# A change to a kernel

A Trainium2 kernel in raw Bass. Each change is traced through the code before it is run; then its result is given, and at the end why.

## The inputs

From the reference program:

~~~python
D_MODEL = 2048
BATCH = 1
SEQ = 256
DEPTH = 1
DEC_BATCH = 8
DEC_SEQ = 1
PAST_LEN = 2048
PAGE_SIZE = 128
N_META = 16
GLA_HEADS = 4
GLA_DK = 128
GLA_DV = 256
GLA_RANK = 16
GLA_TAU = 16.0
GLA_CHUNK = 64
SWA_HEADS = 16
SWA_KV_HEADS = 4
SWA_GROUP = SWA_HEADS // SWA_KV_HEADS
SWA_HD = 64
WINDOW = 128
D_FF = 5632
EPS = 1e-6
GLA_QK = GLA_HEADS * GLA_DK
GLA_V = GLA_HEADS * GLA_DV
SWA_Q = SWA_HEADS * SWA_HD
SWA_KV = SWA_KV_HEADS * SWA_HD
SPLITS = (GLA_QK, GLA_QK, GLA_V, GLA_V, GLA_RANK, SWA_Q, SWA_KV, SWA_KV, D_MODEL, D_MODEL)
IN_PROJ = 2 * GLA_QK + 2 * GLA_V + GLA_RANK + SWA_Q + 2 * SWA_KV + 2 * D_MODEL
kernel_name = "hybrid_gla_swa_macaron_meta_step"
F32 = jnp.float32
_drawn_inputs = setup_inputs
def setup_inputs(seed: int = 0) -> dict:
    key = jax.random.key(seed)
    ks = jax.random.split(key, 32)
    WB = min(WINDOW, PAST_LEN)
    def nrm(k, shape, scale):
        return jax.random.normal(k, shape, F32) * scale
    def gain(k, shape):
        return 1.0 + 0.02 * jax.random.normal(k, shape, F32)
    return {
        "x_prompt": nrm(ks[0], (BATCH, SEQ, D_MODEL), 1.0),
        "x_sample": nrm(ks[1], (DEC_BATCH, DEC_SEQ, D_MODEL), 1.0),
        "cache_meta_k": nrm(ks[2], (DEPTH, DEC_BATCH, N_META, SWA_KV_HEADS, SWA_HD), 1.0),
        "cache_meta_v": nrm(ks[3], (DEPTH, DEC_BATCH, N_META, SWA_KV_HEADS, SWA_HD), 1.0),
        "cache_win_k": nrm(ks[4], (DEPTH, DEC_BATCH, WB, SWA_KV_HEADS, SWA_HD), 1.0),
        "cache_win_v": nrm(ks[5], (DEPTH, DEC_BATCH, WB, SWA_KV_HEADS, SWA_HD), 1.0),
        "state_gla": nrm(ks[6], (DEPTH, DEC_BATCH, GLA_HEADS, GLA_DK, GLA_DV), 1.0),
        "meta_tokens": nrm(ks[7], (N_META, D_MODEL), 1.0),
        "ffn1_norm": gain(ks[8], (DEPTH, D_MODEL)),
        "ffn1_w_in": nrm(ks[9], (DEPTH, D_MODEL, 2 * D_FF), D_MODEL ** -0.5),
        "ffn1_w_out": nrm(ks[10], (DEPTH, D_FF, D_MODEL), D_FF ** -0.5),
        "mix_norm": gain(ks[11], (DEPTH, D_MODEL)),
        "w_in": nrm(ks[12], (DEPTH, D_MODEL, IN_PROJ), D_MODEL ** -0.5),
        "gla_a_up": nrm(ks[13], (DEPTH, GLA_RANK, GLA_QK), GLA_RANK ** -0.5),
        "gla_a_bias": nrm(ks[14], (DEPTH, GLA_QK), 0.1),
        "gla_out_norm": gain(ks[15], (DEPTH, GLA_V)),
        "w_gla_o": nrm(ks[16], (DEPTH, GLA_V, D_MODEL), GLA_V ** -0.5),
        "swa_sinks": nrm(ks[17], (DEPTH, SWA_HEADS), 0.5),
        "w_swa_o": nrm(ks[18], (DEPTH, SWA_Q, D_MODEL), SWA_Q ** -0.5),
        "gate_bias": nrm(ks[19], (DEPTH, 2 * D_MODEL), 0.1),
        "w_out": nrm(ks[20], (DEPTH, D_MODEL, D_MODEL), D_MODEL ** -0.5),
        "ffn2_norm": gain(ks[21], (DEPTH, D_MODEL)),
        "ffn2_w_in": nrm(ks[22], (DEPTH, D_MODEL, 2 * D_FF), D_MODEL ** -0.5),
        "ffn2_w_out": nrm(ks[23], (DEPTH, D_FF, D_MODEL), D_FF ** -0.5),
        "final_norm": gain(ks[24], (D_MODEL,)),
    }
def setup_inputs(seed=0):
    import zlib
    import numpy as np
    out = dict(_drawn_inputs(seed))
    spreads = {}
    factors = {'ffn1_norm': 4.987,
     'gla_out_norm': 59.653,
     'swa_sinks': 64.0,
     'gate_bias': 4.288,
     'ffn2_norm': 21.479,
     'final_norm': 22.479,
     'cache_meta_k': 5.456,
     'cache_meta_v': 4.177,
     'w_swa_o': 3.311}
    for name, (base, spread) in spreads.items():
        noise = np.random.default_rng([zlib.crc32(name.encode()), seed]).standard_normal(out[name].shape)
        drawn = base * np.exp(spread * noise) if base else spread * noise
        out[name] = __import__('jax').numpy.asarray(drawn.astype(out[name].dtype))
    for name, factor in factors.items():
        out[name] = (out[name] * factor).astype(out[name].dtype)
    return out
~~~

## The kernel

This version passes the check below. Parts that the changes do not touch are left out, as marked.

~~~python
from contextlib import ExitStack
import numpy as np
import concourse.bass as bass
from concourse import mybir
ALU = mybir.AluOpType
ACT = mybir.ActivationFunctionType
AX = mybir.AxisListType
F32 = mybir.dt.float32
F32R = mybir.dt.float32r
P = 128
D = 2048
DFF = 5632
KD = D // P
FT = DFF // P
CH = 4
FC = FT // CH
NP_, NS, NM = 256, 8, 16
TR = NP_ + NS
TA = TR + NM
M0 = TR
GH, DK, DV, RANK = 4, 128, 256, 16
# ... lines 22 to 25 left out
NH, HD, WIN = 16, 64, 128
# ... lines 27 to 29 left out
FFN_PAIRS = CH * (FC + KD // 2)
# ... lines 31 to 40 left out
N_PAIRS = FFN2 + FFN_PAIRS
GQ, GK, GV, SQ, SK, SV, KDUP = 0, 4, 8, 16, 24, 26, 28
def build_layer(nc, t):
    ctx = ExitStack()
    with ctx:
        def sb(name, shape, dt=F32):
            return ctx.enter_context(nc.sbuf_tensor(name, shape, dt))
        def sem(name):
            return ctx.enter_context(nc.semaphore(name))
# ... lines 50 to 60 left out
        hT = sb("hT", [P, KD, TA])
        proj = sb("proj", [P, 32, TA])
        rstd = sb("rstd", [P, TA])
# ... lines 64 to 67 left out
        ones = sb("ones", [P, P])
        ident = sb("ident", [P, P])
        gains = sb("gains", [P, 4, KD])
# ... lines 71 to 80 left out
        eps = sb("eps", [P, 1])
        warm = sb("warm", [P, 1])
# ... lines 83 to 93 left out
        acc, sq, std = (at(TA * i, TA) for i in range(5, 8))
        acc2, sq2 = act_a, b_n
# ... lines 96 to 107 left out
        pT_more = [proj[:, 12:14].rearrange("p a t -> p (a t)")[:, 0:512], proj[:, KDUP:KDUP + 2].rearrange("p a t -> p (a t)")[:, 0:512]]
        vm_sparse = proj[:, 9, 0:256].rearrange("p (f j g m) -> p f j g m", f=2, j=4, g=2)
# ... lines 110 to 128 left out
        v_win = proj[:, SK:SK + NS, 0:256]
        v_meta_s = at(512, 256)
        spl, mnz, scan_keep = proj[:, 0:GH, :], proj[:, GH:2 * GH, :], proj[:, 2 * GH, :]
        mask_f = proj[:, 9:12, 0:256]
        a_smp = bc[:, :, NP_:TR]
        km_decay, tab = hT[:, 0:GH, M0:TA], hT[:, GH:2 * GH, M0:TA]
        to_end, before, to_half, half_before, total = tab[:, :, 0:4], tab[:, :, 4:8], tab[:, :, 8:10], tab[:, :, 12:14], tab[:, :, 10:11]
# ... lines 136 to 139 left out
        S_meta, S = at(2112, GH, DV), at(3136, GH, DV)
        oT = proj[:, 8:16, 0:TR]
        SLOT = (1, 0, 2)
        S0 = R[:, 2112:2112 + 3 * GH * DV].rearrange("p (n h v) -> p n h v", n=3, h=GH)
        osq = [proj[:, 0:4, 0:TR], at(5216, 4, TR)]
# ... lines 145 to 150 stand in the diff
        merged, merged_b = proj[:, 0:8, 0:TR], at(0, 8, TR)
        bank = [ctx.enter_context(nc.psum_tensor(f"bank{i}", [P, 512], F32)) for i in range(8)]
        raw_loaded = [sem("raw_loaded0"), sem("raw_loaded1")]
        hi_split, lo_split = sem("hi_split"), sem("lo_split")
        slab_done, bank_free = sem("slab_done"), sem("bank_free")
        gains_loaded = sem("gains_loaded")
        x_loaded = [sem(f"x_loaded{i}") for i in range(4)]
        consts_loaded, tables_loaded = sem("consts_loaded"), sem("tables_loaded")
        eps_set, acc_zero, sq_done, acc_done = sem("eps_set"), sem("acc_zero"), sem("sq_done"), sem("acc_done")
        sq2_done, acc2_done = sem("sq2_done"), sem("acc2_done")
        xhi_done, xlo_done = sem("xhi_done"), sem("xlo_done")
        sumsq_done, std_done, rstd_done = sem("sumsq_done"), sem("std_done"), sem("rstd_done")
        sig_done, acta_done, s_done, shi_done, slo_done = (
            sem(n) for n in ("sig_done", "acta_done", "s_done", "shi_done", "slo_done"))
        gahi_done, galo_done, gad_done, gadT_done = (
            sem(n) for n in ("gahi_done", "galo_done", "gad_done", "gadT_done"))
        kv_out, kdup_done, vtr_done, vtok_done = (sem(n) for n in ("kv_out", "kdup_done", "vtr_done", "vtok_done"))
        scores_done, sc_done, soft_step, exp_done = (
            sem(n) for n in ("scores_done", "sc_done", "soft_step", "exp_done"))
        p_ready, ptr_done, pT_done, so_done, sohi_done, solo_done = (
            sem(n) for n in ("p_ready", "ptr_done", "pT_done", "so_done", "sohi_done", "solo_done"))
        meta_set = sem("meta_set")
        mtr_done, pm_done, sparse_zero, sparse_done, pm_zero = (
            sem(n) for n in ("mtr_done", "pm_done", "sparse_zero", "sparse_done", "pm_zero"))
        kwin_loaded, kmeta_loaded, vwin_loaded, vlast_loaded, vrow_loaded, vmeta_loaded, knew_done, qpad_done = (
            sem(n) for n in ("kwin_loaded", "kmeta_loaded", "vwin_loaded", "vlast_loaded", "vrow_loaded", "vmeta_loaded", "knew_done", "qpad_done"))
        swa_pe, swa_act, swa_dve, wink_out, winv_out = (sem(n) for n in ("swa_pe", "swa_act", "swa_dve", "wink_out", "winv_out"))
        scan_loaded, bias_loaded = sem("scan_loaded"), sem("bias_loaded")
        z_done, prep_act, prep_dve, tab_done, sml_done = (
            sem(n) for n in ("z_done", "prep_act", "prep_dve", "tab_done", "sml_done"))
        aup_zero, mask_step, masks_done = sem("aup_zero"), sem("mask_step"), sem("masks_done")
        own_step, pad_zero = sem("own_step"), sem("pad_zero")
        km_done, kq_diff, kq_exp, kq_mul, lev_pe, att_done = (
            sem(n) for n in ("km_done", "kq_diff", "kq_exp", "kq_mul", "lev_pe", "att_done"))
        meta_tr, meta_tok, smeta_pe, smeta_done, vt_pe, vt_done, kt_pe, kt_done, sfin_pe, sfin_done, o_pe, o_out = (
            sem(n) for n in ("meta_tr", "meta_tok", "smeta_pe", "smeta_done", "vt_pe", "vt_done", "kt_pe", "kt_done",
                             "sfin_pe", "sfin_done", "o_pe", "o_out"))
        state_out, nv_tr, nv_zero, nv_hi, nv_lo = (
            sem(n) for n in ("state_out", "nv_tr", "nv_zero", "nv_hi", "nv_lo"))
        s0_loaded = [sem(f"s0_loaded{i}") for i in range(3)]
        s0_stored = [sem(f"s0_stored{i}") for i in range(3)]
        rhi_done, rlo_done, r_sum = sem("rhi_done"), sem("rlo_done"), sem("r_sum")
        n_pick, n_vbc, n_decay, n_state, n_o, n_oT = (
            sem(n) for n in ("n_pick", "n_vbc", "n_decay", "n_state", "n_o", "n_oT"))
        r_sig, siga_done = sem("r_sig"), sem("siga_done")
        r_done = sem("r_done")
        on_sq, on_add, on_sum, on_std, on_rs, on_w, on_g, ohi_done, olo_done = (
# ... lines 198 to 204 stand in the diff
            return src, (slice(64 * jp, 64 * jp + 64), slice(8 + 2 * g, 10 + 2 * g), slice(blk * WIN, blk * WIN + WIN))
        def decode_out(gp, jp, dst):
            d = dst[64 * jp:64 * jp + 64, 8:16, NP_:TR].rearrange("p (g a j) b -> p a b g j", g=2, a=2)[:, gp]
            s = bank[2][64 * gp:64 * gp + 64, 0:2 * (P + 8)].rearrange("p (g x) -> p g x", g=2)[:, :, 0:P].rearrange(
# ... lines 209 to 212 left out
        def cast(a, like):
            return a.broadcast_to(list(like.shape))
        def half_slab(a):
            return a.rearrange("p (x c) -> p x c", x=2)
        b_tok, k_T, q_T = bc[:, :, 0:NP_], proj[:, GK:GK + GH, 0:NP_], proj[:, GQ:GQ + GH, 0:NP_]
# ... lines 218 to 225 left out
        def diffs(dve, lev):
            out = kq[KQ_OF[lev]]
            if lev <= L64:
# ... lines 229 to 231 left out
                dve.tensor_tensor(o, cast(mid, o), halves_of(b_tok, B, 0), ALU.subtract).then_inc(kq_diff, 1)
                if lev < L64:
                    o = halves_of(out, B, 1)
                    dve.tensor_tensor(o, halves_of(b_tok, B, 1), cast(mid, o), ALU.subtract).then_inc(kq_diff, 1)
            elif lev == L128:
                o, b = (a.rearrange("p h (n c) -> p h n c", n=NB) for a in (out, b_tok))
                dve.tensor_tensor(o[:, :, 0:2], cast(to_half.unsqueeze(3), o[:, :, 0:2]), b[:, :, 0:2],
                                   ALU.subtract).then_inc(kq_diff, 1)
                dve.tensor_tensor(o[:, :, 2:4], b[:, :, 2:4], cast(half_before.unsqueeze(3), o[:, :, 2:4]),
                                   ALU.add).then_inc(kq_diff, 1)
            else:
                o, b = (a.rearrange("p h (n c) -> p h n c", n=NB) for a in (out, b_tok))
                if lev == END:
                    dve.tensor_tensor(o, cast(to_end.unsqueeze(3), o), b, ALU.subtract).then_inc(kq_diff, 1)
                else:
                    dve.tensor_tensor(o, b, cast(before.unsqueeze(3), o), ALU.add).then_inc(kq_diff, 1)
        def decays(act, lev):
            out = kq[KQ_OF[lev]]
            act.wait_ge(kq_diff, DIFFS[lev])
            if lev == L64:
                act.activation(halves_of(out, CP, 0), halves_of(out, CP, 0), ACT.Exp, scale=1.0 / TAU).then_inc(kq_exp, 1)
                act.activation(halves_of(out, CP, 1), halves_of(b_tok, CP, 1), ACT.Exp, scale=1.0 / TAU).then_inc(kq_exp, 1)
            else:
                act.activation(out, out, ACT.Exp, scale=1.0 / TAU).then_inc(kq_exp, 1)
# ... lines 256 to 283 left out
        def place(dve, lev):
            dve.wait_ge(lev_pe, lev + 1)
            for tt in range(2):
                src = bank[BANKS[lev][tt]][:].rearrange("p (h t) -> p h t", h=GH)
                dst = att[tt][:, :, 0:P]
                if lev == D_:
                    dve.tensor_tensor(dst, src, cast(ident[:].unsqueeze(1), dst), ALU.mult).then_inc(att_done, 1)
                else:
                    dve.wait_ge(att_done, ATTS[lev - 1])
                    dve.copy_predicated(dst, cast(masks[:, lev - L1].unsqueeze(1), dst), src).then_inc(att_done, 1)
# ... lines 294 to 297 left out
        def _(sp):
            def load_slab(src, half, b, kt, first=False):
                if not first:
                    sp.wait_ge(lo_split, 2 * half + b - 1)
                sp.dma_start(raw[:, b, 0:kt * P], src).then_inc(raw_loaded[b], 16)
            def load_pairs(w, half0, pairs, kt, i0=0):
                with sp.Fori(i0, pairs) as i:
                    for b in range(2):
                        load_slab(w[bass.ds(i, 1), b], half0 + i, b, kt)
            def load_tokens(q):
                sp.dma_start(hT[:, 4 * q:4 * q + 4, :], t["xT"][:, 4 * q:4 * q + 4, :]).then_inc(x_loaded[q], 16)
            sp.dma_start(gains[:], t["gains"]).then_inc(gains_loaded, 16)
# ... lines 310 to 314 left out
            for dst, name in ((ones, "c_ones"), (ident, "c_ident"), (gbias, "gbias"),
# ... lines 316 to 318 left out
                if name == "a_up":
                    sp.wait_ge(aup_zero, 1)
                sp.dma_start(dst[:] if name != "a_up" else dst, t[name]).then_inc(consts_loaded, 16)
            sp.dma_start(a_up[RANK:2 * RANK], t["a_up"]).then_inc(consts_loaded, 16)
            sp.dma_start(sinks[:], t["sinks"].partition_broadcast(P)).then_inc(consts_loaded, 16)
            sp.dma_start(ga_raw, t["w_ga"]).then_inc(tables_loaded, 16)
            sp.dma_start(scan_keep, t["c_scan"]).then_inc(scan_loaded, 16)
            def ffn(w_in, w_out, half0, first=False):
                for c in range(CH):
                    h = half0 + c * (FC + KD // 2)
# ... lines 329 to 331 left out
            sp.dma_start(dist[:, 0:P], t["c_dist1"][:, 0:P]).then_inc(tables_loaded, 16)
            sp.dma_start(dist[:, P:P + NM], t["c_dist1"][:, 2 * P:]).then_inc(tables_loaded, 16)
            sp.dma_start(dist0, t["c_dist0"]).then_inc(tables_loaded, 16)
# ... lines 335 to 338 left out
            sp.wait_ge(so_done, 4)
            sp.wait_ge(kv_out, 32)
            sp.wait_ge(knew_done, 1)
            sp.dma_start(v_win[VROWS:WIN - 1], t["v_cache"][VROWS:WIN - 1]).then_inc(vlast_loaded, 16)
# ... lines 343 to 345 left out
            load_pairs(t["w_merge"][0:6], GATE_B, 6, KD)
            for n in range(4):
                load_slab(t["w_merge"][12 + n:13 + n, 0], GATE_B2 + n // 2, n % 2, KD)
            load_pairs(t["w_merge"][6:12], MERGE1, 6, KD)
            for n in range(4):
# ... lines 351 to 363 stand in the diff
            sp.wait_ge(state_out, 16)
            for b in range(3):
                sp.wait_ge(s0_stored[b], 16 * len(range(b, NS, 3)))
        @block.gpsimd
        def _(pool):
            pool.memset(eps[:], EPS).then_inc(eps_set, 1)
            pool.memset(a_up, 0.0).then_inc(aup_zero, 1)
            def zero_acc(r):
                if r:
                    pool.wait_ge(sumsq_done, r)
                pool.memset(acc, 0.0).then_inc(acc_zero, 1)
                pool.wait_ge(acc_zero, r + 1)
            def add_square(h, n_sq, T, tiles=1):
                pool.tensor_tensor(sq[:, 0:T], h, h, ALU.mult).then_inc(sq_done, 1)
                pool.wait_ge(sq_done, n_sq)
                pool.tensor_tensor(acc[:, 0:T], acc[:, 0:T], sq[:, 0:T], ALU.add).then_inc(acc_done, tiles)
            zero_acc(0)
            for m in range(0, KD, 2):
                pool.wait_ge(x_loaded[m // 4], 16)
# ... lines 383 to 392 stand in the diff
            def make_mask(i):
                B = 1 << i
                f = mask_f[:, i % 3, 0:P]
                second = f.rearrange("p (n x c) -> p n x c", x=2, c=B)[:, :, 1, :]
                n = P // (2 * B)
# ... lines 398 to 411 left out
            residual_squares(1, SWA_IN - KD // 2, TA)
            pool.wait_ge(prep_dve, 9)
            pool.memset(proj[:, 9, 0:256], 0.0).then_inc(sparse_zero, 1)
            pool.memset(p_meta, 0.0).then_inc(pm_zero, 1)
            pool.wait_ge(bank_free, 2 * GLA_IN)
            pool.dma_start(t["kvT"][:, :, 0:WIN], proj[:, SK:SK + 4, NP_ - WIN:NP_]).then_inc(kv_out, 16)
            pool.dma_start(t["kvT"][:, :, WIN:], proj[:, SK:SK + 4, M0:TA]).then_inc(kv_out, 16)
# ... lines 419 to 460 left out
            for j in range(8):
                if j >= 4:
                    pool.wait_ge(on_g, j - 3)
                pool.tensor_tensor(rsum[:, j % 4], y3_hi[:, j].bitcast(F32), y3_lo[:, j].bitcast(F32),
                                   ALU.add).then_inc(r_sum, 1)
                pool.wait_ge(r_sum, j + 1)
# ... lines 467 to 481 stand in the diff
                act.wait_ge(raw_loaded[b], 16 * (half + 1))
                if not first:
                    act.wait_ge(slab_done, 2 * half + b - 1)
                act.activation(w_hi[:, b, 0:kt * P], raw[:, b, 0:kt * P], ACT.Copy).then_inc(hi_split, 1)
# ... lines 486 to 493 stand in the diff
            def ffn(half0, f0, s_hi, T, r, r_next=None, x_next=None, kt_after=KD):
                for c in range(CH):
                    h0 = half0 + c * (FC + KD // 2)
                    def inner(i, kt_next, last_inner=False, first=False):
                        half, f = h0 + i, f0 + c * FC + i
                        split_hi(half + 1, 0, kt_next)
                        if first:
                            root(r, T)
                        act.wait_ge(bank_free, 2 * half + 1)
# ... lines 503 to 506 left out
                        act.activation(s_hi[:, bass.ds(i, 1), 0:T], s32[:, 0:T], ACT.Copy).then_inc(shi_done, 1)
# ... lines 508 to 511 left out
                    with act.Fori(1 if c == 0 else 0, FC - 1) as i:
                        inner(i, KD)
                    inner(FC - 1, FC, last_inner=True)
                    h1 = h0 + FC
                    last = c == CH - 1
                    def outer(i, kt_next, split=True):
                        for b in range(2):
                            tile_first = isinstance(i, int)
                            if split and not tile_first:
                                split_hi(h1 + i + 1, b, kt_next)
# ... lines 522 to 527 stand in the diff
                        outer(i, FC)
                    outer(KD // 2 - 1, kt_after, split=h1 + KD // 2 < N_PAIRS)
            act.wait_ge(gains_loaded, 16)
            for m in range(KD):
                act.wait_ge(x_loaded[m // 4], 16)
# ... lines 533 to 539 left out
            act.activation(ga_hi, ga_w, ACT.Copy).then_inc(gahi_done, 1)
            act.activation(ga_rest, ga_zero, ACT.Copy).then_inc(gahi_done, 1)
            root(1, TA)
            for n in range(12):
# ... lines 544 to 548 left out
                if n == 3:
                    act.wait_ge(prep_act, 4)
                    act.activation(spl, spl, ACT.Exp, scale=-1.0).then_inc(prep_act, 1)
                    act.wait_ge(prep_act, 5)
                    act.activation(spl, spl, ACT.Ln, bias=1.0).then_inc(prep_act, 1)
                if n == 7:
                    act.wait_ge(prep_dve, 9)
                    act.wait_ge(tab_done, 13)
                    act.activation(km_decay, km_decay, ACT.Exp, scale=1.0 / TAU).then_inc(sml_done, 1)
                    act.activation(a_smp, a_smp, ACT.Exp, scale=1.0 / TAU).then_inc(sml_done, 1)
                    act.activation(total, to_end[:, :, 0:1], ACT.Exp, scale=1.0 / TAU).then_inc(sml_done, 1)
            act.wait_ge(bank_free, 2 * GLA_IN)
            for a in range(2):
                for b in range(2):
                    src, dst = proj[64 * a:64 * a + 64, SK:SK + 2], proj[64 * b:64 * b + 64, KDUP + a:KDUP + 4:2, :]
                    act.activation(dst[:, :, META], src[:, :, M0:TA], ACT.Copy).then_inc(kdup_done, 1)
                    for kc in range(2):
                        act.activation(dst[:, :, CHUNK[kc]], src[:, :, kc * P:kc * P + P], ACT.Copy).then_inc(kdup_done, 1)
            act.wait_ge(sparse_zero, 1)
            for g in range(2):
                src = proj[64 * g:64 * g + 64, SV:SV + 2, M0:TA]
                for f in range(2):
                    dst = vm_sparse[64 * g:64 * g + 64, f, :, g]
                    act.activation(dst, cast(src[:, f:f + 1], dst), ACT.Copy).then_inc(sparse_done, 1)
# ... lines 573 to 579 left out
            def move_meta(u):
                if u % 2:
# ... lines 582 to 586 left out
                    for j in range(4):
                        rows = slice(32 * j, 32 * j + 32)
                        act.activation(p_meta[rows, j], bank[META_BANK[u // 2]][rows, 0:P], ACT.Copy).then_inc(pm_done, 1)
            def move_pT(u):
# ... lines 591 to 593 left out
                for kc in range(u // 2 % 2 + 1):
                    act.activation(pT_of(u, kc), bank[6 + kc][:], ACT.Copy).then_inc(pT_done, 1)
# ... lines 596 to 645 left out
            for e in range(24):
# ... lines 647 to 708 left out
                if e == 13:
# ... lines 710 to 713 left out
                    act.activation(v_split.rearrange("p (a b) -> p a b", a=8),
                                   ones[:].unsqueeze(1).broadcast_to([P, 8, P]), ACT.Copy,
                                   scale=0.0).then_inc(nv_zero, 1)
# ... lines 717 to 737 left out
            for u in range(NS):
# ... lines 739 to 742 left out
                for h in range(GH):
                    act.activation(S0[:, SLOT[u % 3], h], S0[:, SLOT[u % 3], h], ACT.Copy, scale=a_smp[:, h, u:u + 1]).then_inc(n_decay, 1)
                if u:
                    act.wait_ge(n_o, u)
                    act.activation(oT[:, :, NP_ + u - 1], bank[3][:, 0:8], ACT.Copy).then_inc(n_oT, 1)
                split_hi(half + 1, b, KD)
                act.wait_ge(bank_free, 2 * half + b + 1)
                gate_b(8 + u)
            act.wait_ge(n_o, NS)
            act.activation(oT[:, :, NP_ + NS - 1], bank[3][:, 0:8], ACT.Copy).then_inc(n_oT, 1)
# ... lines 753 to 756 left out
            for h in range(GH):
                half, b = GATE_B + 4 + h // 2, h % 2
                split_hi(half + 1, b, KD)
                if h == 0:
                    act.wait_ge(s0_stored[2], 16 * 2)
                    for g in range(GH):
                        act.wait_ge(on_sum, g + 1)
                        act.activation(ostd[:, g], bank[2 + g][:, 0:TR], ACT.Sqrt, bias=eps[:, 0:1],
                                       scale=1.0 / DV).then_inc(on_std, 1)
                if h:
                    for q in range(2 * h - 2, 2 * h):
                        act.wait_ge(on_g, q + 1)
                        act.activation(y3_hi[:, q], ow[:, q % 4], ACT.Copy).then_inc(ohi_done, 1)
                act.wait_ge(bank_free, 2 * half + b + 1)
                gate_b(4 + h)
            for n in range(4):
                half, b = GATE_B2 + n // 2, n % 2
                split_hi(half + 1, b, KD)
                if n == 0:
                    for q in range(2 * GH - 2, 2 * GH):
                        act.wait_ge(on_g, q + 1)
                        act.activation(y3_hi[:, q], ow[:, q % 4], ACT.Copy).then_inc(ohi_done, 1)
                act.wait_ge(bank_free, 2 * half + b + 1)
                act.activation(gate_last[n], gate_last[n], ACT.Sigmoid, bias=gbias[:, 1, n:n + 1]).then_inc(sigb_done, 1)
            with act.Fori(0, 6) as i:
                for b in range(2):
                    split_hi(MERGE1 + i + 1, b, KD)
            def merged_hi(k0, k1, n):
                act.wait_ge(merged_done, n)
                m = merged[:, k0:k1] if k0 < 8 else merged_b[:, k0 - 8:k1 - 8]
                act.activation(x_hi[:, k0:k1, 0:TR], m, ACT.Copy).then_inc(mhi_done, 1)
# ... lines 788 to 796 left out
            with act.Fori(0, KD // 2 - 1) as i:
                for b in range(2):
                    split_hi(W_OUT + i + 1, b, KD)
                    act.wait_ge(bank_free, 2 * (W_OUT + i) + b + 1)
                    tile_hi(2, bass.ds(2 * i + b, 1), y3_hi, TR)
            for b in range(2):
                act.wait_ge(bank_free, 2 * FFN2 - 1 + b)
# ... lines 804 to 810 stand in the diff
                dve.wait_ge(hi_split, 2 * half + b + 1)
                dve.tensor_tensor(w_lo[:, b, 0:kt * P], raw[:, b, 0:kt * P], w_hi[:, b, 0:kt * P].bitcast(F32),
                                  ALU.subtract).then_inc(lo_split, 1)
            def tile_lo(r, m, x, T, n):
                dve.wait_ge(xhi_done, n)
                dve.scalar_tensor_tensor(x[1][:, m, 0:T], hT[:, m, 0:T], gains[:, r, m],
                                         x[0][:, m, 0:T].bitcast(F32), ALU.mult, ALU.subtract).then_inc(xlo_done, 1)
            def inverse(r, T):
                dve.wait_ge(std_done, r + 1)
                dve.reciprocal(rstd[:, 0:T], std[:, 0:T]).then_inc(rstd_done, 1)
                dve.wait_ge(rstd_done, r + 1)
            def ffn(half0, f0, s_hi, s_lo, T, r, r_next=None, x_next=None, kt_after=KD):
                for c in range(CH):
                    h0 = half0 + c * (FC + KD // 2)
                    def inner(i, kt_next, last_inner=False, first=False):
                        half, f = h0 + i, f0 + c * FC + i
                        if first:
                            split_lo(half + 1, 0, kt_next)
                            inverse(r, T)
                        dve.wait_ge(slab_done, 2 * half + 1)
                        dve.tensor_tensor(a_n[:, 0:T], bank[0][:, 0:T], rstd[:, 0:T], ALU.mult).then_inc(bank_free, 1)
# ... lines 832 to 836 left out
                        dve.tensor_tensor(b_n[:, 0:T], bank[1][:, 0:T], rstd[:, 0:T], ALU.mult).then_inc(bank_free, 1)
                        dve.wait_ge(bank_free, 2 * half + 2)
# ... lines 839 to 843 left out
                        dve.tensor_tensor(s_lo[:, bass.ds(i, 1), 0:T], s32[:, 0:T],
                                          s_hi[:, bass.ds(i, 1), 0:T].bitcast(F32), ALU.subtract).then_inc(slo_done, 1)
# ... lines 846 to 849 left out
                    with dve.Fori(1 if c == 0 else 0, FC - 1) as i:
                        inner(i, KD)
                    inner(FC - 1, FC, last_inner=True)
                    h1 = h0 + FC
                    last = c == CH - 1
                    def outer(i, kt_next, split=True):
                        for b in range(2):
                            n, m = 2 * (h1 + i) + b, bass.ds(2 * i + b, 1)
                            dve.wait_ge(slab_done, n + 1)
                            dve.scalar_tensor_tensor(hT[:, m, 0:T], bank[b][:, 0:T], 0.5, hT[:, m, 0:T],
                                                     ALU.mult, ALU.add).then_inc(bank_free, 1)
                            tile_first = isinstance(i, int)
                            if split and not tile_first:
# ... lines 863 to 868 stand in the diff
                        outer(i, FC)
                    outer(KD // 2 - 1, kt_after, split=h1 + KD // 2 < N_PAIRS)
            dve.wait_ge(gains_loaded, 16)
            for m in range(KD):
                tile_lo(0, slice(m, m + 1), (x_hi, x_lo), TA, m + 1)
# ... lines 874 to 876 left out
            dve.tensor_tensor(acc2, hT[:, 1], hT[:, 1], ALU.mult).then_inc(acc2_done, 1)
            for n in range(1, KD // 2):
                dve.tensor_tensor(sq2, hT[:, 2 * n + 1], hT[:, 2 * n + 1], ALU.mult).then_inc(sq2_done, 1)
                dve.wait_ge(sq2_done, n)
                dve.wait_ge(acc2_done, n)
                dve.tensor_tensor(acc2, acc2, sq2, ALU.add).then_inc(acc2_done, 1)
# ... lines 883 to 887 left out
            inverse(1, TA)
            def project(half, b, dst, scale, T, split=True):
                dve.wait_ge(slab_done, 2 * half + b + 1)
                dve.scalar_tensor_tensor(dst, bank[b][:, 0:T], scale, rstd[:, 0:T], ALU.mult, ALU.mult).then_inc(bank_free, 1)
                if split:
                    split_lo(half + 1, b, KD)
            def decay_tables():
# ... lines 895 to 905 left out
                dve.tensor_tensor(km_decay, cast(bc[:, :, TA - 1:TA], km_decay), bc[:, :, M0:TA],
# ... lines 907 to 912 left out
            for i in range(6):
                for b in range(2):
                    T, scale = (TR, HD ** -0.5) if i < 4 else (TA, 1.0)
                    n = 2 * i + b
                    project(SWA_IN + i, b, proj[:, SQ + n, 0:T], scale, T)
                    if n == 0:
                        dve.wait_ge(gad_done, 1)
                        dve.tensor_tensor(gadT, bank[6][:, 0:TA], rstd[:], ALU.mult).then_inc(gadT_done, 1)
# ... lines 921 to 972 left out
            for u in range(8):
                T, scale = (TR, DK ** -0.5) if u < 2 else (TA, 1.0)
# ... lines 975 to 1129 left out
            for h in range(GH):
# ... lines 1131 to 1137 left out
                if h == 1:
                    dve.wait_ge(s0_stored[0], 16 * 3)
                    dve.wait_ge(s0_stored[1], 16 * 3)
                    for g in range(GH):
                        dve.wait_ge(on_std, g + 1)
                        dve.reciprocal(ors[:, g], ostd[:, g]).then_inc(on_rs, 1)
# ... lines 1144 to 1146 left out
                dve.tensor_tensor(merged[:, 4 + h], bank[b][:, 0:TR], rstd[:, 0:TR], ALU.mult).then_inc(bank_free, 1)
# ... lines 1148 to 1152 left out
            for n in range(4):
                half, b = GATE_B2 + n // 2, n % 2
                dve.wait_ge(slab_done, 2 * half + b + 1)
                dve.tensor_tensor(gate_last[n], bank[b][:, 0:TR], rstd[:, 0:TR], ALU.mult).then_inc(bank_free, 1)
# ... lines 1157 to 1161 left out
            def merge(i, tiles, first):
                for b in range(2):
# ... lines 1164 to 1166 left out
                    dve.tensor_tensor(m1, siga[:, bass.ds(n + 4, 1)], bank[b][:, 0:TR], ALU.mult).then_inc(m_step, 1)
                    dve.tensor_tensor(m2, g, bank[2 + b][:, 0:TR], ALU.mult).then_inc(bank_free, 1)
                    dve.wait_ge(m_step, n + 1)
                    dve.wait_ge(bank_free, 2 * half + b + 1)
# ... lines 1171 to 1173 left out
            with dve.Fori(0, 2) as i:
                merge(i, merged, -4)
            with dve.Fori(2, 6) as i:
# ... lines 1177 to 1183 left out
            for n in range(4):
# ... lines 1185 to 1187 left out
                dve.tensor_tensor(m2, gate_last[n], bank[2 + b][:, 0:TR], ALU.mult).then_inc(bank_free, 1)
                dve.wait_ge(m_step, 13 + n)
                dve.wait_ge(bank_free, 2 * half + b + 1)
# ... lines 1191 to 1199 left out
            def residual(i, b, tile_first=False):
                m = bass.ds(2 * i + b, 1)
                dve.wait_ge(slab_done, 2 * (W_OUT + i) + b + 1)
                dve.tensor_tensor(hT[:, m, 0:TR], bank[b][:, 0:TR], hT[:, m, 0:TR], ALU.add).then_inc(bank_free, 1)
                if not tile_first:
                    split_lo(W_OUT + i + 1, b, KD)
                tile_lo(2, m, (y3_hi, y3_lo), TR, 2 * KD + 2 * i + b + 1)
                if tile_first:
                    split_lo(W_OUT + i + 1, b, KD)
            with dve.Fori(0, KD // 2 - 1) as i:
                for b in range(2):
                    residual(i, b)
# ... lines 1212 to 1221 stand in the diff
                pe.wait_ge(hi_split, n + 1)
                if ready is None and beside is None:
                    for half in x:
                        for k in ks:
                            pe.matmul(out, w_hi[:, b, k * P:(k + 1) * P], half[:, k, 0:T],
                                      start=(k == ks[0] and half is x[0]), stop=False)
# ... lines 1228 to 1231 left out
                for k in ks:
                    if ready is not None:
# ... lines 1234 to 1237 left out
                    if beside is not None:
                        beside(k)
                pe.wait_ge(lo_split, n + 1)
                for k in ks:
                    last = pe.matmul(out, w_lo[:, b, k * P:(k + 1) * P], x[0][:, k, 0:T], start=False, stop=(k == ks[-1]))
                    if beside is not None and k != ks[-1]:
                        beside(len(ks) + k)
                return last
            def slab(half, b, kt, x, T, ready=None, first=False, beside=None):
                if not first:
                    pe.wait_ge(bank_free, 2 * half + b - 1)
                product(bank[b][:, 0:T], b, range(kt), x, T, 2 * half + b, ready, beside).then_inc(slab_done, 1)
            def sum_squares(r, T):
                pe.wait_ge(acc_done, KD * (r + 1))
                if r == 0:
                    pe.wait_ge(consts_loaded, 16 * N_CONST)
                    pe.wait_ge(acc2_done, KD // 2)
                    pe.matmul(bank[7][:, 0:T], ones[:], acc2[:, 0:T], start=True, stop=False)
                pe.matmul(bank[7][:, 0:T], ones[:], acc[:, 0:T], start=(r > 0), stop=True).then_inc(sumsq_done, 1)
# ... lines 1257 to 1260 left out
            def ffn(half0, f0, x, s, T, r):
                for c in range(CH):
                    h0 = half0 + c * (FC + KD // 2)
                    i0 = 0
                    if c == 0:
                        slab(h0, 0, KD, x, T, ready=tiles_of_norm(r), first=half0 == 0)
# ... lines 1267 to 1275 left out
                    h1 = h0 + FC
                    slab(h1, 0, FC, s, T, ready=lambda k: pe.wait_ge(slo_done, f0 + c * FC + k + 1))
# ... lines 1278 to 1476 left out
            def decode_outputs(u, n):
# ... lines 1478 to 1484 left out
                last = pe.matmul(bank[3][:, n:n + 1], S0[:, SLOT[u % 3], h, q * P:(q + 1) * P],
                                 proj[:, GQ + h, NP_ + u:NP_ + u + 1], start=True, stop=True)
# ... lines 1487 to 1500 left out
            for h in range(GH):
                slab(GATE_B + 4 + h // 2, h % 2, KD, x, TR)
                if h == 0:
                    pe.wait_ge(n_oT, NS)
                    for g in range(GH):
                        pe.wait_ge(on_add, g // 2 + 1)
                        pe.matmul(bank[2 + g][:, 0:TR], ones[:], osq[g // 2][:, g % 2 * 2], start=True, stop=True).then_inc(on_sum, 1)
            def branches(half, b, ready=None):
                n = 2 * half + b
                pe.wait_ge(bank_free, n - 1)
# ... lines 1511 to 1518 left out
            with pe.Fori(1, 6) as i:
# ... lines 1520 to 1523 left out
            pe.wait_ge(bank_free, 2 * W_OUT - 1)
            product(bank[0][:, 0:TR], 0, (*range(4, KD), *range(4)), x, TR, 2 * W_OUT,
                    ready=lambda k: pe.wait_ge(mlo_done, 5 if k == 3 else k // 4 or 4)).then_inc(slab_done, 1)
            slab(W_OUT, 1, KD, x, TR)
            with pe.Fori(1, KD // 2) as i:
# ... lines 1529 to 1535 stand in the diff
def _cols(np_, v):
    return np_.ascontiguousarray(v.reshape(-1, 128).T)
def kernel(**inputs):
    import numpy as _np
# ... lines 1540 to 1560 left out
    both = _slabs(_np, cat([x["w_gla_o"][0], x["w_swa_o"][0]], 0), KD)
# ... lines 1562 to 1565 left out
    a["gains"] = con(_np.stack([_cols(_np, v) for v in norms], 1))
# ... lines 1567 to 1615 left out
~~~

## The check

Each version is built for the chip and then run in the instruction-level simulator with its race detector on. The run must end, and the outputs must be finite and agree with the reference within bounds. A version can fail by a data race, a semaphore race, a deadlock, NaN or inf, wrong values, a read of memory that it has not written, or a refusal by the build. The simulator fills memory that was never written with NaN and refuses most reads of bytes that still belong to an earlier tile. The race detector takes semaphore waits and drains, with what follows from them, as order. Queue order serves between TensorE's matmuls and transposes, except in the row-tile case below; on another engine it does not order a compute instruction's write after an earlier compute instruction's read, whatever the distance. It also counts as data races, when nothing orders them, two engines on one PSUM bank and 32-partition quadrant, reads included; two matmuls from different row tiles of one tiling mode into one bank and quadrant; and two Pool instructions in which different Q7 cores both read or both write the same 16 partitions, the cores being counted from each operand's start partition. A wait on an engine's compute instruction covers its earlier compute instructions. Most reads of SBUF or PSUM bytes last written under another tensor's name are refused, padding included.

## Change 1, to the kernel above

~~~diff
--- before.py
+++ after.py
@@ -145,6 +145,9 @@
         ostd, ors = at(4160, GH, TR), at(2112, GH, TR)
         ow, rsum = at(5216, 4, TR), proj[:, 0:4, 0:TR]
         m1, m2 = at(5184, TR), at(5184 + TR, TR)
+        h_gain, last_square = proj[:, 0:KD, 0:TR], acc2[:, 0:TR]
+        Y_DVE = [(0, 4), (4, 8), (8, 11)]
+        Y_POOL = [(11, 14), (14, 16)]
         gate_last = [at(3168, TR), at(3168 + TR, TR), at(3168 + 2 * TR, TR), at(6272, TR)]
         r_act, r_sg = proj[:, 0:2, 0:TR // 2], proj[:, 2:4, 0:TR // 2]
         siga = proj[:, 16:32, 0:TR]
@@ -198,7 +201,8 @@
             sem(n) for n in ("on_sq", "on_add", "on_sum", "on_std", "on_rs", "on_w", "on_g", "ohi_done", "olo_done"))
         sigb_done, m_step, merged_done, mhi_done, mlo_done = (
             sem(n) for n in ("sigb_done", "m_step", "merged_done", "mhi_done", "mlo_done"))
-        y_done, y_gain, y_last, y_out = (sem(n) for n in ("y_done", "y_gain", "y_last", "y_out"))
+        y_done, y_gain, y_pool, y_out = (sem(n) for n in ("y_done", "y_gain", "y_pool", "y_out"))
+        last_sq_done, rstd_copied = sem("last_sq_done"), sem("rstd_copied")
         def branch_rows(p, gi, jp):
             g, blk = unit(2 * p + gi)
             src = bank[6][64 * gi:64 * gi + 64, :].rearrange("p (j e q) -> p e j q", j=2, e=2)[:, jp]
@@ -351,13 +355,10 @@
                 load_slab(t["w_merge"][12 + n:13 + n, 1], MERGE2 + n // 2, n % 2, KD)
             load_pairs(t["w_o"], W_OUT, KD // 2, KD)
             ffn(t["w2_in"], t["w2_out"], FFN2)
-            for q in range(4):
-                if q < 3:
-                    sp.wait_ge(y_done, 4 * q + 4)
-                else:
-                    sp.wait_ge(y_last, 4)
-                sp.dma_start(t["yT"][:, 4 * q:4 * q + 4, :], hT[:, 4 * q:4 * q + 4, 0:TR]).then_inc(y_out, 16)
-            sp.wait_ge(y_out, 64)
+            for q, (m0, m1_) in enumerate(Y_DVE):
+                sp.wait_ge(y_done, q + 1)
+                sp.dma_start(t["yT"][:, m0:m1_, :], h_gain[:, m0:m1_]).then_inc(y_out, 16)
+            sp.wait_ge(y_out, 16 * (len(Y_DVE) + len(Y_POOL)))
             sp.wait_ge(kv_out, 32)
             sp.wait_ge(wink_out, 16)
             sp.wait_ge(winv_out, 16)
@@ -383,10 +384,10 @@
                 if m:
                     pool.wait_ge(acc_done, m)
                 add_square(hT[:, m, :], m // 2 + 1, TA, tiles=2)
-            def residual_squares(r, half0, T):
+            def residual_squares(r, half0, T, tiles=KD):
                 pool.wait_ge(bank_free, 2 * half0)
                 zero_acc(r)
-                with pool.Fori(0, KD) as m:
+                with pool.Fori(0, tiles) as m:
                     pool.wait_ge(bank_free, 2 * half0 + m + 1)
                     pool.wait_ge(acc_done, KD * r + m)
                     add_square(hT[:, bass.ds(m, 1), 0:T], KD * r - KD // 2 + m + 1, T)
@@ -467,15 +468,11 @@
                 pool.wait_ge(on_w, j + 1)
                 pool.tensor_tensor(ow[:, j % 4], ow[:, j % 4], rsum[:, j % 4], ALU.mult).then_inc(on_g, 1)
             residual_squares(2, W_OUT, TR)
-            residual_squares(3, N_PAIRS - KD // 2, TR)
-            for m in range(KD - 4, KD):
-                h = hT[:, m, 0:TR]
-                pool.tensor_tensor(h, h, gains[:, 3, m:m + 1].broadcast_to([P, TR]), ALU.mult).then_inc(y_gain, 1)
-            pool.wait_ge(rstd_done, 4)
-            for m in range(KD - 4, KD):
-                h = hT[:, m, 0:TR]
-                pool.wait_ge(y_gain, m - KD + 5)
-                pool.tensor_tensor(h, h, rstd[:, 0:TR], ALU.mult).then_inc(y_last, 1)
+            residual_squares(3, N_PAIRS - KD // 2, TR, tiles=KD - 1)
+            pool.wait_ge(rstd_copied, 1)
+            for m in range(Y_POOL[0][0], KD):
+                pool.wait_ge(y_gain, m + 1)
+                pool.tensor_tensor(h_gain[:, m], h_gain[:, m], rstd[:, 0:TR], ALU.mult).then_inc(y_pool, 1)
         @block.scalar
         def _(act):
             def split_hi(half, b, kt, first=False):
@@ -486,8 +483,11 @@
             def tile_hi(r, m, x, T):
                 act.activation(x[:, m, 0:T], hT[:, m, 0:T], ACT.Copy,
                                scale=gains[:, r, m]).then_inc(xhi_done, 1)
-            def root(r, T):
-                act.activation(warm[:], eps[:, 0:1], ACT.Sqrt)
+            def tile_gain(m):
+                act.activation(h_gain[:, m], hT[:, m, 0:TR], ACT.Copy, scale=gains[:, 3, m]).then_inc(y_gain, 1)
+            def root(r, T, warmed=False):
+                if not warmed:
+                    act.activation(warm[:], eps[:, 0:1], ACT.Sqrt)
                 act.wait_ge(sumsq_done, r + 1)
                 act.activation(std[:, 0:T], bank[7][:, 0:T], ACT.Sqrt, bias=eps[:, 0:1],
                                scale=1.0 / D).then_inc(std_done, 1)
@@ -522,6 +522,11 @@
                             if last and x_next is not None:
                                 act.wait_ge(bank_free, 2 * (h1 + i) + b + 1)
                                 tile_hi(r_next, bass.ds(2 * i + b, 1), x_next, T)
+                            if last and x_next is None:
+                                if tile_first and b == 1:
+                                    act.activation(warm[:], eps[:, 0:1], ACT.Sqrt)
+                                act.wait_ge(bank_free, 2 * (h1 + i) + b + 1)
+                                tile_gain(bass.ds(2 * i + b, 1))
                             if split and tile_first:
                                 split_hi(h1 + i + 1, b, kt_next)
                     with act.Fori(0, KD // 2 - 1) as i:
@@ -804,7 +809,12 @@
                 tile_hi(2, slice(KD - 2 + b, KD - 1 + b), y3_hi, TR)
                 split_hi(FFN2, b, KD)
             ffn(FFN2, FT, x_hi, TR, 2)
-            root(3, TR)
+            root(3, TR, warmed=True)
+            act.wait_ge(rstd_done, 4)
+            act.activation(rstd[:, 0:TR], bank[6][:, 0:TR], ACT.Copy).then_inc(rstd_copied, 1)
+            for m0, m1_ in Y_POOL:
+                act.wait_ge(y_pool, m1_ - Y_POOL[0][0])
+                act.dma_start(t["yT"][:, m0:m1_, :], h_gain[:, m0:m1_]).then_inc(y_out, 16)
         @block.vector
         def _(dve):
             def split_lo(half, b, kt):
@@ -863,6 +873,10 @@
                                 split_lo(h1 + i + 1, b, kt_next)
                             if last and x_next is not None:
                                 tile_lo(r_next, m, x_next, T, KD * r_next + 2 * i + b + 1)
+                            if last and x_next is None and tile_first and b == 1:
+                                dve.wait_ge(bank_free, 2 * N_PAIRS)
+                                dve.tensor_tensor(last_square, hT[:, KD - 1, 0:TR], hT[:, KD - 1, 0:TR],
+                                                  ALU.mult).then_inc(last_sq_done, 1)
                             if split and tile_first:
                                 split_lo(h1 + i + 1, b, kt_next)
                     with dve.Fori(0, KD // 2 - 1) as i:
@@ -1212,10 +1226,13 @@
             for b in range(2):
                 residual(KD // 2 - 1, b, tile_first=True)
             ffn(FFN2, FT, x_hi, x_lo, TR, 2)
-            inverse(3, TR)
-            for m in range(KD - 4):
-                dve.scalar_tensor_tensor(hT[:, m, 0:TR], hT[:, m, 0:TR], gains[:, 3, m:m + 1], rstd[:, 0:TR],
-                                         ALU.mult, ALU.mult).then_inc(y_done, 1)
+            dve.wait_ge(std_done, 4)
+            dve.reciprocal(bank[6][:, 0:TR], std[:, 0:TR]).then_inc(rstd_done, 1)
+            dve.wait_ge(rstd_done, 4)
+            for m0, m1_ in Y_DVE:
+                y = h_gain[:, m0:m1_]
+                dve.wait_ge(y_gain, m1_)
+                dve.tensor_tensor(y, y, cast(bank[6][:, 0:TR].unsqueeze(1), y), ALU.mult).then_inc(y_done, 1)
         @block.tensor
         def _(pe):
             def product(out, b, ks, x, T, n, ready=None, beside=None):
@@ -1529,7 +1546,10 @@
                 for b in range(2):
                     slab(W_OUT + i, b, KD, x, TR)
             ffn(FFN2, FT, y, x, TR, 2)
-            sum_squares(3, TR)
+            pe.wait_ge(acc_done, KD * 4 - 1)
+            pe.matmul(bank[7][:, 0:TR], ones[:], acc[:, 0:TR], start=True, stop=False)
+            pe.wait_ge(last_sq_done, 1)
+            pe.matmul(bank[7][:, 0:TR], ones[:], last_square, start=False, stop=True).then_inc(sumsq_done, 1)
 def _slabs(np_, w, kt):
     K, N = w.shape
     return np_.ascontiguousarray(w.reshape(kt, 128, N // 128, 128).transpose(2, 1, 0, 3)).reshape(N // 128, 128, kt * 128)
~~~

### Trace

**Step 1. The hunks in order.**
- Hunk 1: adds views `h_gain` (proj tiles 0 to 15, columns 0:TR), `last_square` (the first TR columns of `acc2`, which is `act_a`), and the groups `Y_DVE`, `Y_POOL`.
- Hunk 2: semaphore `y_last` goes; `y_pool`, `last_sq_done`, `rstd_copied` come.
- Hunk 3: SP stores three groups from `h_gain`, then waits `y_out` for five stores.
- Hunk 4: `residual_squares` gets a trip count `tiles`.
- Hunk 5: Pool squares 15 tiles in round 3, waits `rstd_copied`, then multiplies tiles 11 to 15 in `h_gain` by `rstd`.
- Hunk 6: adds `tile_gain`; `root` can skip its warm-up Sqrt.
- Hunk 7: ScalarE's last outer loop calls `tile_gain` per tile and warms Sqrt before the last one.
- Hunk 8: ScalarE copies `bank[6]` to `rstd`, then issues two stores.
- Hunk 9: VectorE squares hT tile 15 into `last_square`.
- Hunk 10: VectorE puts the reciprocal in `bank[6]` and multiplies three groups of `h_gain` by it.
- Hunk 11: TensorE sums `acc`, then `last_square`, in `bank[7]`.

**Step 2. Group counts.** `Y_DVE` covers 0:4, 4:8, 8:11 and `Y_POOL` covers 11:14, 14:16, so all 16 tiles are stored once. SP waits `y_done` 1, 2, 3, and VectorE increments once per group. Pool increments `y_pool` for m = 11..15; ScalarE waits 14-11 = 3 and 16-11 = 5. SP's final wait is 16 * 5 = 80, the sum of all `y_out` increments. Two queues feed that semaphore, but only the complete total satisfies the wait, so no partial count can be mistaken.

**Step 3. Does the sum of squares still count up?** In round 3 Pool zeroes `acc`, then trips m = 0, 7, 14 wait `acc_done` 48, 55, 62 and raise it to 49, 56, 63. `sq_done` waits are 48 - 8 + m + 1: 41, 48, 55, in step with one increment per trip. TensorE waits `KD * 4 - 1` = 63, which the 15th tile supplies. Tile 15 enters through `last_square`. The first matmul has `start=True`, the second `start=False`, with the same bank, partitions and columns, so it accumulates.

**Step 4. Is `last_square` safe to write?** VectorE waits `bank_free` 2 * N_PAIRS, reached by the last residual update of tile 15, so hT tile 15 is complete when read. `act_a` was last used in the inner loop of FFN2; the accesses of VectorE there precede that increment. The VectorE wait for ScalarE's `shi_done` there lies in left-out lines (839 to 843). The TensorE read is guarded by `last_sq_done`.

**Step 5. Does ScalarE gain each tile after its update?** Trip i = 0, b = 0 waits `bank_free` 2*h1 + 1; i = 3, b = 1 waits 2*h1 + 8; the last waits 2*h1 + 16. Each is the count that VectorE's residual for that tile raises. `y_gain` runs 1 to 16 in ScalarE order. Operands match the form in `tile_hi`: tile m as `bass.ds`, scale a [P, 1] SBUF value. The branch needs `x_next is None`, true for `ffn(FFN2, FT, x_hi, TR, 2)`; the FFN1 call stands in left-out lines.

**Step 6. Is proj 0:16 free then?** `merged` is proj 0:8, and `m1`, `m2` lie elsewhere. FFN2 takes `x_hi` and `x_lo` for s and `y3` for x; the placement of `y3` is left out. The printed readers of proj (merge, mixer) finish before W_OUT, whose results feed `bank_free` values far below those waited for. No printed line reads proj in FFN2.

**Step 7. The reciprocal in `bank[6]`.** A 4-byte VectorE write to PSUM is legal. TR is 264, inside 512 columns. FFN2's printed slabs use banks 0 and 1, and the sum uses bank 7. The later product takes `h_gain` from SBUF and only one input from PSUM, the broadcast row, so the one-PSUM-input rule is kept. VectorE waits `rstd_done` 4 for its own write before reading. Nothing wrong with the operands themselves.

**Step 8. Who reads `bank[6]` after that?** There are two readers. ScalarE:
`act.wait_ge(rstd_done, 4)`
`act.activation(rstd[:, 0:TR], bank[6][:, 0:TR], ACT.Copy).then_inc(rstd_copied, 1)`.
VectorE:
`dve.wait_ge(rstd_done, 4)`
then per group `dve.wait_ge(y_gain, m1_)` and `dve.tensor_tensor(y, y, cast(bank[6]...), ALU.mult)`.
Could a wait put them in order? The first VectorE product needs `rstd_done` 4 and `y_gain` 4. `y_gain` 4 comes from the fourth `tile_gain`, long before ScalarE's Sqrt of `bank[7]`; even `y_gain` 11, for the third group, precedes it. The only signal from the copy is `rstd_copied`, and only Pool waits for it. In the other direction, ScalarE waits for no `y_done`, and its `y_pool` waits come after the copy. So both engines are released by the same `rstd_done` value and both read all four quadrants of bank 6. The Trainium skill, on PSUM, states that ScalarE and VectorE reading one bank and quadrant at once raise a collision, reads against reads included, and the colliding readers mostly get wrong data. The check counts that pair as a data race. All VectorE groups are unordered with the copy, since no later one gains a newer ScalarE signal.

**Step 9. The `rstd` overwrite.** ScalarE writes `rstd` after `rstd_done` 4, which covers VectorE's earlier reads of it in FFN2. Pool reads it after `rstd_copied`. This access is ordered, so it adds no second fault.

**Step 10. Bank 7 and the tail waits.** ScalarE reads `bank[7]` after `sumsq_done` 4, set by the second matmul. The reciprocal waits `std_done` 4. Pool waits `y_gain` m + 1 = 12..16 before its in-place products, and its tiles are disjoint from VectorE's 0 to 10. No cycle appears: ScalarE's copy needs only the reciprocal, Pool needs the copy, and the stores need Pool.

**Step 11. Weighing.** Counts, coverage and arithmetic hold, and no hang shows. The finding is the pair on bank 6: ScalarE's copy to `rstd` beside VectorE's first group product, with no wait in either direction on any schedule. A race detector should report it as a PSUM bank conflict. The remaining doubts rest on left-out lines and are weaker. The forecast is a data race.

Verdict before the run: it fails with a data race (chance of passing: 4 in 100).

### Result

The version failed with a data race.

~~~text
PsumBankConflict: PSUM bank conflict (core 0): DVE READ(bank6) and the earlier Activation READ(bank6) both use PSUM bank 6, partitions 0-31, and nothing orders them: the earlier instruction is Activation instruction #950 and engine DVE is only synchronized with Activation instructions through #949.
Prior Instruction I-2633 : ACT Activation wait:S[rstd_done]>=4 out=[dt.float32@rstd_set:[[280, 128], [1, 264]]] in=[dt.float32@bank6_set:[[512, 128], [1, 264]], 0, 1, 0] func=ActivationFunctionType.Copy  update:S[rstd_copied]++1
Current Instruction I-4816 : DVE TensorTensor wait:S[y_gain]>=4 out=[dt.float32@proj_set:[[8960, 128], [280, 4], [1, 264]]] in=[dt.float32@proj_set:[[8960, 128], [280, 4], [1, 264]], dt.float32@bank6_set:[[512, 128], [0, 4], [1, 264]]] op=AluOpType.mult  update:S[y_done]++1
~~~

## Trying a fix

Step 8 found it. ScalarE's copy I-2633, released by `rstd_done` 4, and VectorE's first product I-4816, waiting `y_gain` 4, both read `bank6`. VectorE is synchronized with ScalarE only through #949, while the copy is #950. A wait for `rstd_copied` before the products orders all three groups.

~~~diff
--- before.py
+++ after.py
@@ -1230,4 +1230,5 @@
             dve.reciprocal(bank[6][:, 0:TR], std[:, 0:TR]).then_inc(rstd_done, 1)
             dve.wait_ge(rstd_done, 4)
+            dve.wait_ge(rstd_copied, 1)
             for m0, m1_ in Y_DVE:
                 y = h_gain[:, m0:m1_]
~~~

`rstd_copied` reaches 1 when the copy completes, so every VectorE read of `bank[6]` then follows ScalarE's read. No cycle arises: the copy needs `rstd_done` 4, which VectorE raises before the new wait, and the wait consumes no count needed by Pool. VectorE still multiplies from PSUM. The remaining risk is a fault hidden behind this one, such as an unordered reuse of `act_a` or `proj` through left-out lines; the printed counts make that unlikely. Chance of passing: 88 in 100.

The patched version passed the check.

The run confirms the cause and the wait on `rstd_copied`; no second fault showed on the simulator, and the patched version was not run on a chip. The patch cures the fault: the copy completes before each of the three group products. It gives up the overlap of VectorE's first product with that copy. A wait for `y_done` 3 before the copy would order the pair too, but would hold Pool back behind VectorE's groups.

## Why change 1 failed

The check and the Trainium skill's page on PSUM give the rule: two engines on one bank and quadrant conflict, reads included. Before the change, `inverse(3, TR)` wrote `rstd` in SBUF, where VectorE and Pool read it, and no tail product touched bank 6.

A chip would be exposed too (not run): one semaphore value releases both reads, and overlapping ScalarE and VectorE reads raise `PSUM_COLLISION` and mostly return wrong data.

The trace in hindsight. Step 8 decided it, and the run of the changed kernel bore it out. Recounted: `acc_done` 63, `y_out` 80, and `y_pool` waits of 3 and 5 all stand. Step 4 rested partly on lines 839 to 843, and steps 5 and 6 on the left-out FFN1 call and the placement of `y3`. The patched version keeps `h_gain`, `last_square` and `tile_gain`, so its simulator pass settles those doubts for the check only.

To carry over. When a change puts a value in PSUM and lets ScalarE and VectorE both read it, look for a wait or a chain of waits that puts one read after the other. A shared wait on the producer orders neither reader against the other, and unordered reads of one bank and quadrant by two engines already conflict.
